# A change to a kernel

A Trainium2 kernel in raw Bass. Each change is traced through the code before it is run; then its result is given, and at the end why.

## The inputs

From the reference program:

~~~python
D_MODEL = 1024
BATCH = 1
SEQ = 512
DEPTH = 1
GRID_W = 64
CTX_LEN = 256
N_MIXERS = 4
EPS = 1e-6
N_MOD = 6
FNET_GROUPS = 4
FNET_GROUP_DIM = D_MODEL // FNET_GROUPS
NA_HEADS = 16
NA_HEAD_DIM = D_MODEL // NA_HEADS
NA_WIN_ROWS = 8
NA_WIN_COLS = 16
SG_CHUNK = 128
SG_GROUPS = 4
SG_DIM = D_MODEL
SG_GROUP_DIM = SG_DIM // SG_GROUPS
ATT_HEADS = 16
ATT_KV_HEADS = 4
ATT_GROUP = ATT_HEADS // ATT_KV_HEADS
ATT_HEAD_DIM = D_MODEL // ATT_HEADS
ATT_Q_BLOCK = 128
ROPE_THETA = 10000.0
FFN_DIM = 2816
FFN_CONV = 3
CONV_WIDTH = D_MODEL
CONV_K = 3
RET_HEADS = 4
RET_QK_DIM = D_MODEL // RET_HEADS
RET_V_DIM = 2 * RET_QK_DIM
RET_QK = RET_HEADS * RET_QK_DIM
RET_V = RET_HEADS * RET_V_DIM
CHUNK = 128
ROPE_BASE = 10000.0
D_FF = -(-8 * D_MODEL // (3 * 256)) * 256
IN_SIZES = (CONV_WIDTH, CONV_WIDTH, CONV_WIDTH, RET_QK, RET_QK, RET_V, RET_V, D_MODEL, D_MODEL)
N_IN = sum(IN_SIZES)
_drawn_inputs = setup_inputs
def setup_inputs(seed=0):
    out = dict(first_inputs(seed))
    for name, value in second_inputs(seed + 1).items():
        if name != "x":
            out[name + "_2"] = value
    return out
def setup_inputs(seed=0):
    import zlib
    import numpy as np
    out = dict(_drawn_inputs(seed))
    spreads = {}
    factors = {'b_mod': 3.503,
     'g_norm_mix': 8.0,
     'g_norm_ffn': 6.199,
     'b_ffn_conv': 21.598,
     'g_ret_2': 3.775}
    for name, (base, spread) in spreads.items():
        noise = np.random.default_rng([zlib.crc32(name.encode()), seed]).standard_normal(out[name].shape)
        drawn = base * np.exp(spread * noise) if base else spread * noise
        out[name] = jnp.asarray(drawn.astype(out[name].dtype))
    for name, factor in factors.items():
        out[name] = (out[name] * factor).astype(out[name].dtype)
    return out
~~~

## The kernel

This version passes the check below. Parts that the changes do not touch are left out, as marked.

~~~python
from contextlib import ExitStack
import numpy as np
import concourse.bass as bass
from concourse import mybir
P = 128
D = 1024
T = 512
KT = D // P
TT = T // P
FF = 2816
FT = FF // P
GROUP = 256
HEADS, QK, V = 4, 256, 512
QT, VT = QK // P, V // P
EPS = 1e-6
PANEL = 8 * P
RAW, SPLIT = 4, 2
MOD_STEPS = 2
MOD_LOADS = KT // MOD_STEPS
MOD_AFTER = {0: 2, 4: 3, 7: 4}
MOD_DIRECT = (2, 2, 0, 0, 0, 0)
PAIR = 2
QUAD = 4
DOWN = FT // 2
REL = T + (TT - 1) * P
FNET = 0
UP = [FNET + KT, 0]
DN = [UP[0] + PAIR * FT, 0]
MIX = DN[0] + 2 * DOWN
GATE = MIX + 3 * KT
HEAD0 = GATE + 2 * KT
HEAD1 = HEAD0 + 2 * QT + VT + KT + VT
HEADP = 2 * QT + VT + VT + VT
ROUT = HEAD1 + (HEADS - 1) * HEADP
WO = ROUT + VT
UP[1] = WO + KT
DN[1] = UP[1] + PAIR * FT
PANELS = DN[1] + 2 * DOWN
XC, GB, GC, WQ, WK, WV, GSW, GA, GR = np.cumsum([0, D, D, D, D, D, 2 * D, 2 * D, D]).tolist()
VECTORS = [("c", KT), ("b_mod", 6 * KT), ("g_norm_mix", KT),
# ... lines 41 to 47 left out
COLS = _n
EARLY = AT["g_norm_ffn"]
S_XR, S_DFT, S_DFTD, S_U = 0, 8, 12, 14
S_CONV, S_RET, S_MERGE, S_Q, S_K, S_V, S_S = 0, 0, 4, 8, 10, 12, 16
# ... lines 52 to 65 left out
def build(nc, t, out):
    F32, F32R = mybir.dt.float32, mybir.dt.float32r
    ALU, ACT = mybir.AluOpType, mybir.ActivationFunctionType
    MUL, ADD, SUB = ALU.mult, ALU.add, ALU.subtract
    ds = bass.ds
    ctx = ExitStack()
    with ctx:
        def sb(name, shape, dt=F32):
            return ctx.enter_context(nc.sbuf_tensor(name, shape, dt))
        def sem(name):
            return ctx.enter_context(nc.semaphore(name))
        res = sb("res", [P, KT, T])
        act_hi, act_lo = sb("act_hi", [P, KT, T], F32R), sb("act_lo", [P, KT, T], F32R)
# ... lines 79 to 87 left out
        mod = sb("mod", [P, 6 * KT])
# ... lines 89 to 93 left out
        ps = ctx.enter_context(nc.psum_tensor("ps", [P, 8, T], F32))
        early = tmp[:, 4, :]
        dec, silu_c, gain_mix, shift_dc, udc = (early[:, EARLY + 8 * i:EARLY + 8 * (i + 1)] for i in range(5))
# ... lines 97 to 102 left out
        tmp_flat = tmp[:, :, :].rearrange("p s t -> p (s t)")
        tmp_wide = tmp[:, 5:7, :].rearrange("p s t -> p (s t)")[:, 0:REL]
        def col(name, i=0):
            return cols[:, ds(i + AT[name] - EARLY, 1)]
        def early_cols(name, i, n):
            return early[:, AT[name] + i:AT[name] + i + n]
        def late_cols(name, n):
            return cols[:, AT[name] - EARLY:AT[name] - EARLY + n]
        def u_tile(m):
            return tmp[:, 0, :] if m == 0 else ps[:, m % 7, :]
        def f32(ap):
            return ap.bitcast(F32)
        def mod_place(c, k):
            if c == 1:
                return k - KT // 2 if k >= KT // 2 else None
            return k if c == 0 else (k + KT // 2) % KT
        def mod_weights(c, k, n=1):
            at = mod_place(c, k)
            return modw_res[:, k:k + n, :] if at is None else modw[:, at:at + n, :]
        def mod_loaded(c, k):
            at = mod_place(c, k)
            if at is None:
                return modw_res_loaded[k // MOD_STEPS], 16
            before = [b for b in range(c) if any(mod_place(b, j) == at for j in range(KT))]
            return modw_loaded[at // MOD_STEPS], 16 * (len(before) + 1)
        def mod_acc(c):
            first = 2 if c in (1, 3) else 5
            return tmp_flat[:, first * T:first * T + D - MOD_DIRECT[c] * P]
        x_loaded = [sem(f"x_loaded{i}") for i in range(TT)]
        early_loaded, dft_loaded, dftd_loaded, cols_loaded, dec_loaded = sem("early_loaded"), sem("dft_loaded"), sem("dftd_loaded"), sem("cols_loaded"), sem("dec_loaded")
        rope_loaded, ident_loaded, xt_loaded, rel_loaded = sem("rope_loaded"), sem("ident_loaded"), sem("xt_loaded"), sem("rel_loaded")
        modw_loaded = [sem(f"modw_loaded{i}") for i in range(MOD_LOADS)]
        modw_res_loaded = [sem(f"modw_res_loaded{i}") for i in range(MOD_LOADS // 2)]
        raw_loaded = [sem(f"raw_loaded{i}") for i in range(RAW)]
        dft_hi_made, dft_split = sem("dft_hi_made"), sem("dft_split")
        hi_made, split_done, panel_used = sem("hi_made"), sem("split_done"), sem("panel_used")
        consts_set = sem("consts_set")
        chain, act_chain = sem("chain"), sem("act_chain")
        silu_c_made, x_squared, x_std, x_rstd = sem("silu_c_made"), sem("x_squared"), sem("x_std"), sem("x_rstd")
        xr_hi_made, xr_made = sem("xr_hi_made"), sem("xr_made")
        lg_exp, lg_made = sem("lg_exp"), sem("lg_made")
        mod_step, mod_direct, mod_summed, u_scale_made, gate2_made = (
            sem(n) for n in ("mod_step", "mod_direct", "mod_summed", "u_scale_made", "gate2_made"))
        res_scaled, sums_ready, o_recip = sem("res_scaled"), sem("sums_ready"), sem("o_recip")
        u_done, u0_copied, u_hi_made, u_made = sem("u_done"), sem("u0_copied"), sem("u_hi_made"), sem("u_made")
        f_ready, f_done, f_q_copied, f_made, f_hi_made = sem("f_ready"), sem("f_done"), sem("f_q_copied"), sem("f_made"), sem("f_hi_made")
        act_ready = sem("act_ready")
        fnet_done, fnet_free = sem("fnet_done"), sem("fnet_free")
        res_squared, squares_added = sem("res_squared"), sem("squares_added")
        norm_summed, norm_std, norm_rstd = sem("norm_summed"), sem("norm_std"), sem("norm_rstd")
        norm_spread, normed, norm_hi_made = sem("norm_spread"), sem("normed"), sem("norm_hi_made")
        up_done, conv_step, silu_made, prod_made, prod_hi_made, wide_ready = (
            [sem(f"{n}{f}") for f in range(2)]
            for n in ("up_done", "conv_step", "silu_made", "prod_made", "prod_hi_made", "wide_ready"))
        dn_done, dn_free = [sem("dn_done0"), sem("dn_done1")], [sem("dn_free0"), sem("dn_free1")]
# ... lines 158 to 175 left out
        def _(sp):
            def view(w, k):
                return w.rearrange("(k p) n -> p k n", k=k)
            w_up = view(t["w_ffn_up"], KT)
            w_in = view(t["w_in_2"], KT)
            w_out_r = t["w_r_out_2"].rearrange("(h k p) n -> p h k n", h=HEADS, k=VT)
            def panel(p, slot, src, blocks, first=False):
                if not first:
                    sp.wait_ge(split_done, p - RAW + 1)
                dst = raw[:, slot, :].rearrange("p (k n) -> p k n", k=blocks)
                sp.dma_start(dst, src).then_inc(raw_loaded[slot], 16)
            def mod_chunk(c):
                for k in range(0, KT, MOD_STEPS):
                    at = mod_place(c, k)
                    if at is None:
                        sp.wait_ge(xr_made, TT)
                        sp.wait_ge(xr_hi_made, TT)
                    before = [(b, j) for b in range(c) for j in range(KT) if at is not None and mod_place(b, j) == at]
                    if before:
                        b, j = before[-1]
                        sp.wait_ge(mod_step, b * KT + j + MOD_STEPS)
                        if MOD_DIRECT[b]:
                            sp.wait_ge(mod_direct, sum(n > 0 for n in MOD_DIRECT[:b + 1]))
                    sp.dma_start(mod_weights(c, k, MOD_STEPS), view(t["w_mod"], KT)[:, k:k + MOD_STEPS, c * D:(c + 1) * D]
                                 ).then_inc(mod_loaded(c, k)[0], 16)
            w_fnet = view(t["w_fnet_out"], KT)
            def fnet_panel(m):
                panel(FNET + m, m % RAW, w_fnet[:, :, m * P:(m + 1) * P], KT, first=m < RAW)
            sp.dma_start(early[:, 0:EARLY], t["columns"][:, 0:EARLY]).then_inc(early_loaded, 16)
            sp.dma_start(raw[:, 0:2, :].rearrange("p s n -> p (s n)").rearrange("p (k n) -> p k n", k=TT),
                         view(t["dft_tokens"], TT)).then_inc(dft_loaded, 16)
            for a in range(TT):
                sp.dma_start(x_tok[:, a, :], t["x"][a * P:(a + 1) * P, :]).then_inc(x_loaded[a], 16)
            mod_chunk(0)
            mod_chunk(1)
            sp.dma_start(raw[:, 2, :].rearrange("p (k n) -> p k n", k=2), view(t["dft_features"], 2)).then_inc(dftd_loaded, 16)
            sp.wait_ge(dft_split, 2)
            fnet_panel(0)
            fnet_panel(1)
            mod_chunk(2)
            sp.dma_start(cols[:, :], t["columns"][:, EARLY:]).then_inc(cols_loaded, 16)
            sp.dma_start(ident[:, :], t["identity"]).then_inc(ident_loaded, 16)
            sp.dma_start(dec, t["decays"]).then_inc(dec_loaded, 16)
            sp.wait_ge(mod_step, KT + KT // 2)
            sp.wait_ge(mod_direct, 2)
            sp.dma_start(res[:, :, :], view(t["x_t"], KT)).then_inc(xt_loaded, 16)
            sp.wait_ge(dft_split, 3)
            fnet_panel(2)
            fnet_panel(3)
            mod_chunk(3)
            fnet_panel(4)
            fnet_panel(5)
            mod_chunk(4)
            fnet_panel(6)
            fnet_panel(7)
            sp.dma_start(rope[:, :, :], t["rope"].rearrange("s p n -> p s n")).then_inc(rope_loaded, 16)
            def up_panels(f, j, u):
                base = UP[f] + PAIR * j
                slot = (UP[f] + PAIR * u) % RAW
                if f == 0:
                    g, v = w_up[:, :, ds(j * P, P)], w_up[:, :, ds(j * P + FF, P)]
                else:
                    g, v = (view(t[n], KT)[:, :, ds(j * P, P)] for n in ("w_ff_gate_2", "w_ff_up_2"))
                panel(base, slot, g, KT)
                panel(base + 1, (slot + 1) % RAW, v, KT)
            def ffn_panels(f, w_down, peel=0):
                for j in range(peel):
                    up_panels(f, j, j % 2)
                if peel:
                    mod_chunk(5)
                with sp.Fori(peel // 2, FT // 2) as i:
                    for u in range(2):
# ... lines 248 to 261 left out
            def rel_table(h):
                if isinstance(h, int):
                    assert h == 0
                else:
                    sp.wait_ge(s_decayed, h * TT)
                sp.dma_start(decay[:, :], t["relative"]).then_inc(rel_loaded, 16)
            def head_projections(h, base, b0):
                for u in range(2 * QT):
                    src = w_in[:, :, ds(h * QK + (WQ, WK)[u // QT] + (u % QT) * P, P)]
                    panel(base + u, (b0 + u) % RAW, src, KT)
                for u in range(VT):
                    src = w_in[:, 2 * u:2 * u + 2, ds(h * V + WV, V)]
                    panel(base + 2 * QT + u, (b0 + u) % RAW, src, 2)
            def head_gate(h, base, b0):
                for u in range(VT):
                    panel(base + u, (b0 + u) % RAW, w_in[:, :, ds(h * V + GSW + u * P, P)], KT)
            def ret_out(h, base, b0):
                for u in range(VT):
                    if isinstance(h, int):
                        src = w_out_r[:, h, :, 2 * u * P:2 * (u + 1) * P]
                    else:
                        src = w_out_r[:, ds(h, 1), :, 2 * u * P:2 * (u + 1) * P].rearrange("p h k n -> p (h k) n")
                    panel(base + u, (b0 + u) % RAW, src, VT)
# ... lines 285 to 302 left out
            for m in range(KT):
                sp.wait_ge(out_made, m + 1)
                sp.dma_start(out[m * P:(m + 1) * P, :], gates[:, m, :]).then_inc(out_stored, 16)
            sp.wait_ge(out_stored, 16 * KT)
        @block.gpsimd
        def _(pool):
# ... lines 309 to 312 left out
            for n, (slots, s0) in enumerate((((0, 1), S_DFT), ((1, 2), S_DFT + 2), ((2, 3), S_DFTD))):
# ... lines 314 to 319 left out
                nc.gpsimd.tensor_tensor(dst_lo, src, f32(dst_hi), SUB).then_inc(dft_split, 1)
            def split(p, slot, two, loads, first=False):
                pool.wait_ge(raw_loaded[slot], loads)
                if not first:
                    pool.wait_ge(panel_used, p - SPLIT + 1)
                nc.gpsimd.tensor_tensor(w_hi[:, two, 0:1], raw[:, slot, 0:1], zero[:, :], ADD)
                nc.gpsimd.tensor_scalar(w_hi[:, two, 1:], raw[:, slot, 1:], 1.0, 0.0, MUL, ADD).then_inc(hi_made, 1)
                pool.wait_ge(hi_made, p + 1)
                nc.gpsimd.tensor_tensor(w_lo[:, two, :], raw[:, slot, :], f32(w_hi[:, two, :]), SUB).then_inc(split_done, 1)
            for p in range(RAW):
                split(p, p, p % SPLIT, 16, first=p < SPLIT)
                if p == SPLIT - 1:
                    for m in range(KT):
                        pool.wait_ge(f_hi_made, m + 1)
                        nc.gpsimd.tensor_tensor(act_lo[:, m, :], tmp[:, 1 + 2 * (m % 2), :], f32(act_hi[:, m, :]), SUB
                                                ).then_inc(f_ready, 1)
            with pool.Fori(1, PANELS // RAW) as i:
                for u in range(RAW):
                    split(i * RAW + u, u, u % SPLIT, i * 16 + 16)
        @block.tensor
        def _(pe):
            mm = nc.tensor.matmul
            def product(o, w, wl, a, al, start, stop, opens=False):
                ins = mm(o, w, a, start=start, stop=False)
                if opens:
                    ins.then_inc(panel_used, 1)
                mm(o, wl, a, start=False, stop=False)
                return mm(o, w, al, start=False, stop=stop)
            def w_block(two, b, n=P):
                return w_hi[:, two, b * n:(b + 1) * n], w_lo[:, two, b * n:(b + 1) * n]
            def tile(o, p, two, a_hi, a_lo, ready=None, k=KT, part=0, parts=1):
                if part == 0:
                    pe.wait_ge(split_done, p + 1)
                for b in range(k):
                    if ready:
                        pe.wait_ge(ready[0], ready[1] + b + 1)
                    ins = product(o, *w_block(two, parts * b + part), a_hi[:, b, :], a_lo[:, b, :], b == 0, b == k - 1,
                                  opens=not (isinstance(p, int) and p == 0) and part == 0 and b == 0)
                return ins
            def dft_tokens(tiles):
                for k in range(TT):
                    if tiles[0] == 0:
                        pe.wait_ge(xr_made, k + 1)
                    for m in tiles:
                        ins = product(ps[:, m % 7, :], xr_hi[:, k, m * P:(m + 1) * P], xr_lo[:, k, m * P:(m + 1) * P],
                                      wide_hi[:, S_DFT + k, :], wide_lo[:, S_DFT + k, :], k == 0, k == TT - 1)
                        if k == TT - 1:
                            ins.then_inc(u_done, 1)
            def mod_blocks(c):
                for k in range(0, KT, MOD_STEPS):
                    pe.wait_ge(*mod_loaded(c, k))
                for u in range(KT - MOD_DIRECT[c], KT):
                    for k in range(KT):
                        ins = mm(ps[:, 7, c * KT + u:c * KT + u + 1], mod_weights(c, k)[:, 0, u * P:(u + 1) * P],
                                 silu_c[:, k:k + 1], start=k == 0, stop=k == KT - 1)
                ins.then_inc(mod_direct, 1)
            def mod_sums(c):
                pe.wait_ge(mod_step, KT * (c + 1))
                for u in range(KT - MOD_DIRECT[c]):
                    ins = mm(ps[:, 7, c * KT + u:c * KT + u + 1], mod_acc(c)[:, u * P:(u + 1) * P], ones[:, 0:1],
                             start=True, stop=True)
                ins.then_inc(mod_summed, 1)
            pe.wait_ge(dft_split, 2)
            pe.wait_ge(consts_set, 3)
            dft_tokens(range(4))
            dft_tokens([4])
            pe.wait_ge(silu_c_made, 1)
            mod_blocks(0)
            dft_tokens([5])
            dft_tokens([6])
            mod_sums(0)
            pe.wait_ge(u0_copied, 1)
            dft_tokens([7])
            mod_blocks(1)
            mod_sums(1)
            pe.wait_ge(dft_split, 3)
            half = T // 2
            for m in range(KT):
                if m < 3:
                    pe.wait_ge(u_made, 2 * m + 3)
                else:
                    pe.wait_ge(f_made, 3 * (m - 2))
                pe.wait_ge(u_made, m // 2 * 2 + 2)
                g, e = m // 2, m % 2
                for part, (c0, n) in enumerate(((0, half + 2), (half, half))):
                    for k in range(2):
                        sl = slice(part * GROUP + e * P, part * GROUP + (e + 1) * P)
                        ins = product(ps[:, 1 + 2 * (m % 3) + part, 0:n], wide_hi[:, S_DFTD + k, sl], wide_lo[:, S_DFTD + k, sl],
                                      wide_hi[:, S_U + 2 * g + k, c0:c0 + n], wide_lo[:, S_U + 2 * g + k, c0:c0 + n],
                                      k == 0, k == 1)
                ins.then_inc(f_done, 1)
            pe.wait_ge(f_made, 3 * KT)
            for m in range(KT):
                if m >= 4:
                    pe.wait_ge(fnet_free, m - 3)
                tile(ps[:, m % 4, :], FNET + m, m % 2, act_hi, act_lo, (f_ready, 0) if m == 0 else None
                     ).then_inc(fnet_done, 1)
                if m in MOD_AFTER:
                    mod_sums(MOD_AFTER[m])
            def norm(n, sums, spreads, bank_sum, banks, s_in, n_in, s_sum, s_rstd, n_rstd, s_out):
                pe.wait_ge(s_in, n_in)
                for i, sq in enumerate(sums):
                    for a in range(TT):
                        ins = mm(ps[:, bank_sum, TT * i + a:TT * i + a + 1], sq[:, a * P:(a + 1) * P], ones[:, 0:1],
                                 start=True, stop=True)
                ins.then_inc(s_sum, 1)
                pe.wait_ge(s_rstd, n_rstd)
                for i, diag in enumerate(spreads):
                    for a in range(TT):
                        ins = mm(ps[:, banks[i], a * P:(a + 1) * P], ones[:, :], diag[:, a * P:(a + 1) * P],
                                 start=True, stop=True)
                ins.then_inc(s_out, 1)
            def ffn_up(f, act_base):
                def pair(j, u, first=False):
                    if not first:
                        pe.wait_ge(prod_made[f], j - 1)
                    for s in range(PAIR):
                        tile(ps[:, 2 * u + s, :], j * PAIR + UP[f] + s, s, act_hi, act_lo,
                             (act_ready, act_base) if first and u + s == 0 else None).then_inc(up_done[f], 1)
                for j in range(2):
                    pair(j, j, first=True)
                with pe.Fori(1, FT // 2) as i:
                    for u in range(2):
                        pair(i * 2 + u, u)
            def down_panel(f, q, k, two, p, order, start=False, stop=False, a0=None):
                pe.wait_ge(split_done, p + 1)
                if q == 0:
                    pe.wait_ge(wide_ready[f], k * 2 + 2)
                for n, (o, c) in enumerate(order):
                    a_hi, a_lo = (w[:, k * 2 + c, :] for w in (wide_hi, wide_lo))
                    ins = product(ps[:, 4 * q + o, :], *w_block(two, c * QUAD + o), a_hi, a_lo, start and c == 0, stop and c == 1,
                                  opens=n == 0)
                    if stop and c == 1:
                        ins.then_inc(dn_done[f], 1)
            def ffn_down(f):
                pe.wait_ge(prod_made[f], FT)
                by_c = [(o, c) for c in range(2) for o in range(QUAD)]
                by_o = [(o, c) for o in range(QUAD) for c in range(2)]
                for q in range(2):
                    p = DN[f] + q * DOWN
                    if f == 0 and q == 1:
                        mod_sums(5)
                        pe.wait_ge(gate2_made, 1)
                    down_panel(f, q, 0, p % 2, p, by_c, start=True)
                    with pe.Fori(0, (DOWN - 3) // 2) as i:
                        for u in range(2):
                            down_panel(f, q, i * 2 + u + 1, (p + 1 + u) % 2, i * 2 + p + 1 + u, by_c)
                    down_panel(f, q, DOWN - 2, (p + DOWN - 2) % 2, p + DOWN - 2, by_c)
                    down_panel(f, q, DOWN - 1, (p + DOWN - 1) % 2, p + DOWN - 1, by_o, stop=True)
            norm(0, [tmp[:, 0, :]], [tmp[:, 2, :]], 4, [5], squares_added, KT - 1, norm_summed, norm_rstd, 1, norm_spread)
            ffn_up(0, 0)
            ffn_down(0)
            norm(1, [tmp[:, 0, :], tmp[:, 1, :]], [tmp[:, 3, :], tmp[:, 4, :]], 0, [1, 2],
                 squares_added, 2 * (KT - 1), norm_summed, norm_rstd, 2, norm_spread)
            def conv_tiles(j, u, first=False):
                if not first:
                    pe.wait_ge(mix_free, j - 1)
                for s in range(3):
                    tile(ps[:, (3 + 3 * u + s) % 8, :], j * 3 + MIX + s, (u + s) % 2, act_hi, act_lo,
                         (act_ready, KT) if first and u + s == 0 else None).then_inc(mix_done, 1)
            for j in range(2):
                conv_tiles(j, j, first=True)
            with pe.Fori(1, KT // 2) as i:
                for u in range(2):
                    conv_tiles(i * 2 + u, u)
            pe.wait_ge(mix_free, KT - 1)
            for g in range(4):
                tile(ps[:, 1 + g, :], GATE + g, g % 2, act_hi, act_lo).then_inc(gate_done, 1)
            with pe.Fori(1, 2 * KT // 4) as i:
                for u in range(4):
                    pe.wait_ge(gate_free, i * 4 + u - 3)
                    tile(ps[:, 1 + u, :], i * 4 + GATE + u, u % 2, act_hi, act_lo).then_inc(gate_done, 1)
            pe.wait_ge(mix_free, KT)
            pe.wait_ge(gate_free, 2 * KT)
            def head_projections(h, base):
                for u in range(2 * QT):
                    if u == 2 * QT - 1 and not isinstance(h, int):
                        pe.wait_ge(ret_made, h * VT)
                    tile(ps[:, u, :], base + u, u % 2, act_hi, act_lo).then_inc(qk_done, 1)
                for u in range(VT):
                    p = base + 2 * QT + u
# ... lines 501 to 509 left out
            def scores(h):
                pe.wait_ge(rot_ready, h * 2 * QT + 2 * QT)
                for a in range(TT):
                    sl = slice(a * P, (a + 1) * P)
                    for k in range(QT):
                        ins = product(ps[:, a, :], wide_hi[:, S_K + k, sl], wide_lo[:, S_K + k, sl],
                                      wide_hi[:, S_Q + k, :], wide_lo[:, S_Q + k, :], k == 0, k == QT - 1)
                    ins.then_inc(s_done, 1)
            def attend(h):
                pe.wait_ge(v_ready, h * TT + TT)
                for e in range(VT):
                    sl = slice(e * P, (e + 1) * P)
                    for k in range(TT):
                        if e == 0:
                            pe.wait_ge(s_ready, h * TT + k + 1)
                        ins = product(ps[:, 4 + e, :], wide_hi[:, S_V + k, sl], wide_lo[:, S_V + k, sl],
                                      wide_hi[:, S_S + k, :], wide_lo[:, S_S + k, :], k == 0, k == TT - 1)
                    ins.then_inc(o_done, 1)
            def head_gate(h, base):
                pe.wait_ge(mid_free, h * KT + KT)
                for e in range(VT):
                    if e >= 2:
                        pe.wait_ge(gsw_silu, h * VT + e - 1)
                    tile(ps[:, e % 2, :], base + e, e % 2, act_hi, act_lo).then_inc(gsw_done, 1)
                    if e == 0:
                        pe.wait_ge(o_added, h * (VT - 1) + VT - 1)
# ... lines 536 to 561 left out
            for m in range(KT):
# ... lines 563 to 566 left out
                tile(ps[:, m % 4, :], HEAD0 + 2 * QT + VT + m, m % 2, wide_hi[:, S_CONV:S_CONV + KT, :],
                     wide_lo[:, S_CONV:S_CONV + KT, :], (mix_ready, 0) if m == 0 else None).then_inc(mid_done, 1)
            attend(0)
            head_gate(0, HEAD1 - VT)
# ... lines 571 to 579 left out
            for m in range(KT):
                if m >= 4:
                    pe.wait_ge(wo_free, m - 3)
                tile(ps[:, 4 + m % 4, :], WO + m, m % 2, wide_hi[:, S_MERGE:S_MERGE + KT, :], wide_lo[:, S_MERGE:S_MERGE + KT, :],
                     (merge_ready, 0) if m == 0 else None).then_inc(wo_done, 1)
            norm(2, [tmp[:, 0, :]], [tmp[:, 2, :]], 4, [5], squares_added, 3 * (KT - 1), norm_summed, norm_rstd, 3, norm_spread)
            ffn_up(1, 2 * KT)
# ... lines 587 to 589 left out
        def _(act):
            do = nc.scalar.activation
            def hi_of(dst, src, made, **how):
                do(dst, src, ACT.Identity, **how).then_inc(made, 1)
            act.wait_ge(early_loaded, 16)
            do(silu_c, early_cols("c", 0, KT), ACT.Silu).then_inc(silu_c_made, 1)
            act.wait_ge(consts_set, 3)
            do(small[:, 6, 0:1], eps[:, :], ACT.Sqrt)
            def x_squares(a):
                act.wait_ge(x_loaded[a], 16)
                if a:
                    act.wait_ge(x_squared, a)
                do(tmp[:, 0:2, :].rearrange("p s t -> p (s t)"), x_tok[:, a, :], ACT.Square,
                   accum_out=small[:, 0, a:a + 1]).then_inc(x_squared, 1)
                act.wait_ge(x_squared, a + 1)
                do(small[:, 1, a:a + 1], small[:, 0, a:a + 1], ACT.Sqrt, scale=1.0 / D, bias=eps[:, :]).then_inc(x_std, 1)
            def x_hi(a):
                act.wait_ge(x_rstd, a + 1)
                hi_of(xr_hi[:, a, :], x_tok[:, a, :], xr_hi_made, scale=small[:, 2, a:a + 1])
# ... lines 609 to 617 left out
            do(tmp[:, 0, :], ps[:, 0, :], ACT.Identity).then_inc(u0_copied, 1)
            act.wait_ge(u_scale_made, 3)
            do(wide_hi[:, S_U:S_U + KT, 0:1], udc.rearrange("p (k o) -> p k o", o=1), ACT.Identity)
            for m in range(KT):
                hi_of(wide_hi[:, S_U + m, 1:T], u_tile(m)[:, 1:T], u_hi_made, scale=gain_mix[:, m:m + 1])
            def f_hi(m):
                act.wait_ge(f_made, 3 * (m + 1))
                hi_of(act_hi[:, m, :], tmp[:, 1 + 2 * (m % 2), :], f_hi_made)
# ... lines 626 to 637 left out
            def squares(n, free, two=False):
                do(small[:, 6, 0:1], eps[:, :], ACT.Sqrt)
                for m in range(KT):
                    act.wait_ge(free, m + 1)
                    if m >= 2:
                        act.wait_ge(squares_added, n * (KT - 1) + m - 1)
                    if two:
                        do(tmp[:, 1 if m == 0 else 3, :], res[:, m, :], ACT.Square, scale=col("g_final", m))
                    do(tmp[:, 0 if m == 0 else 2 if two else 1, :], res[:, m, :], ACT.Square).then_inc(res_squared, 1)
            def norm_hi(n, shift=False):
                act.wait_ge(norm_summed, n + 1)
                bank = (4, 0, 4, 0)[n]
                do(small[:, 0, :], ps[:, bank, 0:TT], ACT.Sqrt, scale=1.0 / D, bias=eps[:, :]).then_inc(norm_std, 1)
                if n == 1:
                    act.wait_ge(sums_ready, 1)
                    do(small[:, 3, :], small[:, 2, :], ACT.Sqrt, scale=1.0 / D, bias=eps[:, :]).then_inc(norm_std, 1)
                if n < 3:
                    for k in range(KT):
                        act.wait_ge(normed, n * KT + k + 1)
                        hi_of(act_hi[:, k, :], tmp[:, 5 + k % 2, :], norm_hi_made,
                              **({"bias": mod[:, 3 * KT + k:3 * KT + k + 1]} if shift else {}))
            def ffn_gate(f):
                def pair(j, u):
                    if f == 0:
                        act.wait_ge(conv_step[f], j * 3 + 3)
                        do(tmp[:, 1, :], tmp[:, 0, :], ACT.Silu).then_inc(silu_made[f], 1)
                    else:
                        act.wait_ge(up_done[f], j * 2 + 1)
                        do(tmp[:, 1, :], ps[:, 2 * u, :], ACT.Silu).then_inc(silu_made[f], 1)
                    act.wait_ge(prod_made[f], j + 1)
                    do(wide_hi[:, j, :], tmp[:, 2, :], ACT.Identity
                       ).then_inc(prod_hi_made[f], 1)
# ... lines 670 to 712 left out
                def gate(e):
                    act.wait_ge(gsw_done, h * VT + e + 1)
                    do(tmp[:, e, :], ps[:, e % 2, :], ACT.Silu).then_inc(gsw_silu, 1)
                def ret_hi(e):
                    act.wait_ge(ret_made, h * VT + e + 1)
                    hi_of(wide_hi[:, S_RET + e, :], tmp[:, e, :], ret_hi_made)
# ... lines 719 to 740 left out
        def _(dve):
            tt, ts, stt = nc.vector.tensor_tensor, nc.vector.tensor_scalar, nc.vector.scalar_tensor_tensor
            links = [0]
            def link(ins):
                links[0] += 1
                ins.then_inc(chain, 1)
                dve.wait_ge(chain, links[0])
            def lo_of(dst, src, hi, made, ready, n):
                dve.wait_ge(made, n)
                tt(dst, src, f32(hi), SUB).then_inc(ready, 1)
            def x_rstds(a):
                dve.wait_ge(x_std, a + 1)
                nc.vector.reciprocal(small[:, 2, a:a + 1], small[:, 1, a:a + 1]).then_inc(x_rstd, 1)
            def x_lo(a):
                dve.wait_ge(x_rstd, a + 1)
                dve.wait_ge(xr_hi_made, a + 1)
                stt(out=xr_lo[:, a, :], in0=x_tok[:, a, :], scalar=small[:, 2, a:a + 1], in1=f32(xr_hi[:, a, :]),
                    op0=MUL, op1=SUB).then_inc(xr_made, 1)
            x_rstds(0)
            x_lo(0)
            x_rstds(1)
            x_rstds(2)
            x_lo(1)
            x_rstds(3)
            x_lo(2)
            x_lo(3)
            def mod_chunk(c):
                if c == 2:
                    dve.wait_ge(mod_summed, 1)
                acc = mod_acc(c)
                for k in range(KT):
                    w = mod_weights(c, k)[:, 0, 0:D - MOD_DIRECT[c] * P]
                    if k % MOD_STEPS == 0:
                        dve.wait_ge(*mod_loaded(c, k))
                    if k == 0:
                        ts(acc, w, silu_c[:, 0:1], None, MUL).then_inc(mod_step, 1)
                    else:
                        dve.wait_ge(mod_step, KT * c + k)
                        stt(out=acc, in0=w, scalar=silu_c[:, k:k + 1], in1=acc, op0=MUL, op1=ADD).then_inc(mod_step, 1)
            def mod_columns(c0, c1):
                s = slice(c0 * KT, c1 * KT)
                b = early_cols("b_mod", c0 * KT, (c1 - c0) * KT)
                dve.wait_ge(mod_summed, c1)
                return tt(mod[:, s], ps[:, 7, s], b, ADD)
            dve.wait_ge(silu_c_made, 1)
            mod_chunk(0)
            mod_chunk(1)
            link(mod_columns(0, 2))
            stt(out=gain_mix, in0=mod[:, KT:2 * KT], scalar=1.0, in1=early_cols("g_norm_mix", 0, KT),
                op0=ADD, op1=MUL).then_inc(u_scale_made, 1)
            ts(shift_dc, mod[:, 0:KT], float(T), None, MUL).then_inc(u_scale_made, 1)
            dve.wait_ge(u_scale_made, 2)
            dve.wait_ge(u_done, KT)
            dve.wait_ge(u0_copied, 1)
            nc.vector.tensor_copy(udc[:, 0:1], tmp[:, 0, 0:1])
            nc.vector.tensor_copy(udc[:, 1:7].rearrange("p (k o) -> p k o", o=1), ps[:, 1:7, 0:1])
            link(nc.vector.tensor_copy(udc[:, 7:8], ps[:, 0, 0:1]))
            link(tt(udc, udc, gain_mix, MUL))
            tt(udc, udc, shift_dc, ADD).then_inc(u_scale_made, 1)
            for m in range(KT):
                dve.wait_ge(u_hi_made, m + 1)
                if m == 0:
                    dve.wait_ge(u_scale_made, 3)
                    tt(wide_lo[:, S_U:S_U + KT, 0:1], udc.rearrange("p (k o) -> p k o", o=1), f32(wide_hi[:, S_U:S_U + KT, 0:1]), SUB)
                stt(out=wide_lo[:, S_U + m, 1:T], in0=u_tile(m)[:, 1:T], scalar=gain_mix[:, m:m + 1],
                    in1=f32(wide_hi[:, S_U + m, 1:T]), op0=MUL, op1=SUB).then_inc(u_made, 1)
            half = T // 2
            for m in range(KT):
                even, odd, f = ps[:, 1 + 2 * (m % 3), :], tmp[:, 2 * (m % 2), :], tmp[:, 1 + 2 * (m % 2), :]
                if m >= 2:
                    dve.wait_ge(f_ready, m - 1)
                dve.wait_ge(f_q_copied, m + 1)
                tt(f[:, 1:half], even[:, 1:half], odd[:, 1:half], SUB).then_inc(f_made, 1)
                tt(f[:, T - 1:half:-1], even[:, 1:half], odd[:, 1:half], ADD).then_inc(f_made, 1)
                nc.vector.tensor_copy(f[:, 0:half + 1:half], even[:, 0:half + 1:half]).then_inc(f_made, 1)
            mod_chunk(2)
            link(mod_columns(2, 3))
            dve.wait_ge(cols_loaded, 16)
            link(tt(gain_12[:, :], late_cols("g_final", KT), late_cols("g_mix_2", KT), MUL))
            def add_squares(n, m, two=False):
                if m:
                    dve.wait_ge(res_squared, n * KT + m + 1)
                    if two:
                        tt(tmp[:, 1, :], tmp[:, 1, :], tmp[:, 3, :], ADD)
                    tt(tmp[:, 0, :], tmp[:, 0, :], tmp[:, 2 if two else 1, :], ADD).then_inc(squares_added, 1)
                    dve.wait_ge(squares_added, n * (KT - 1) + m)
            dve.wait_ge(xt_loaded, 16)
            for m in range(KT):
                dve.wait_ge(fnet_done, m + 1)
                stt(out=res[:, m, :], in0=ps[:, m % 4, :], scalar=mod[:, 2 * KT + m:2 * KT + m + 1], in1=res[:, m, :],
                    op0=MUL, op1=ADD).then_inc(fnet_free, 1)
                if m == 0:
                    dve.wait_ge(f_ready, KT)
                    mod_chunk(3)
                if m == 2:
                    mod_chunk(4)
                if m:
                    add_squares(0, m - 1)
            add_squares(0, KT - 1)
            link(mod_columns(3, 5))
            link(stt(out=gain_ffn[:, :], in0=mod[:, 4 * KT:5 * KT], scalar=1.0,
                     in1=late_cols("g_norm_ffn", KT), op0=ADD, op1=MUL))
            def diag(dst, rstd, done=None):
                for a in range(TT):
                    ins = ts(dst[:, a * P:(a + 1) * P], ident[:, :], rstd[:, a:a + 1], None, MUL)
                return ins.then_inc(done, 1) if done else ins
            dve.wait_ge(ident_loaded, 16)
            def norm(n, gain, shift=False):
                dve.wait_ge(norm_std, n + 1 + (n > 1))
                if n:
                    dve.wait_ge(norm_rstd, n)
                link(nc.vector.reciprocal(small[:, 1, :], small[:, 0, :]))
                if n == 1:
                    link(tt(small[:, 4, :], small[:, 1, :], small[:, 1, :], MUL))
                    tt(small[:, 2, :], small[:, 4, :], ps[:, 0, TT:2 * TT], MUL).then_inc(sums_ready, 1)
                    dve.wait_ge(norm_std, 3)
                    link(nc.vector.reciprocal(small[:, 5, :], small[:, 3, :]))
                    link(tt(small[:, 6, :], small[:, 5, :], small[:, 1, :], MUL))
                    diag(tmp[:, 3, :], small[:, 6, :])
                    diag(tmp[:, 4, :], small[:, 1, :], norm_rstd)
                else:
                    diag(tmp[:, 2, :], small[:, 1, :], norm_rstd)
                dve.wait_ge(norm_spread, n + 1)
                spread = ps[:, (5, 1, 5, 1)[n], :]
                for k in range(KT + 1):
                    if k < KT:
                        dst = tmp[:, 5 + k % 2, :] if n < 3 else gates[:, k, :]
                        if n < 3 and k >= 2:
                            dve.wait_ge(act_ready, n * KT + k - 1)
                        stt(out=dst, in0=res[:, k, :], scalar=gain(k), in1=spread, op0=MUL, op1=MUL
                            ).then_inc(normed if n < 3 else out_made, 1)
                    if k == 0 or n == 3:
                        continue
                    k -= 1
                    dve.wait_ge(norm_hi_made, n * KT + k + 1)
                    hi = f32(act_hi[:, k, :])
                    if shift:
                        stt(out=act_lo[:, k, :], in0=tmp[:, 5 + k % 2, :], scalar=mod[:, 3 * KT + k:3 * KT + k + 1], in1=hi,
                            op0=ADD, op1=SUB).then_inc(act_ready, 1)
                    else:
                        tt(act_lo[:, k, :], tmp[:, 5 + k % 2, :], hi, SUB).then_inc(act_ready, 1)
            def ffn_product(f):
                def pair(j, u):
                    dve.wait_ge(up_done[f], j * 2 + 2 - (f == 0))
                    if f == 0:
                        g = ps[:, 2 * u, :]
                        w = [col("w_ffn_conv", j + FT * i) for i in range(3)]
                        c = tmp[:, 0, :]
                        ts(c, g, w[1], col("b_ffn_conv", j), MUL, ADD).then_inc(conv_step[f], 1)
                        dve.wait_ge(conv_step[f], j * 3 + 1)
                        stt(out=c[:, 1:T], in0=g[:, 0:T - 1], scalar=w[0], in1=c[:, 1:T], op0=MUL, op1=ADD).then_inc(conv_step[f], 1)
                        dve.wait_ge(conv_step[f], j * 3 + 2)
                        stt(out=c[:, 0:T - 1], in0=g[:, 1:T], scalar=w[2], in1=c[:, 0:T - 1], op0=MUL, op1=ADD).then_inc(conv_step[f], 1)
                        dve.wait_ge(up_done[f], j * 2 + 2)
                    dve.wait_ge(silu_made[f], j + 1)
                    tt(tmp[:, 2, :], ps[:, 2 * u + 1, :], tmp[:, 1, :], MUL).then_inc(prod_made[f], 1)
                    hi, lo = (w[:, j, :] for w in (wide_hi, wide_lo))
                    lo_of(lo, tmp[:, 2, :], hi, prod_hi_made[f], wide_ready[f], j + 1)
                    dve.wait_ge(wide_ready[f], j + 1)
                with dve.Fori(0, FT // 2) as i:
                    for u in range(2):
                        pair(i * 2 + u, u)
            norm(0, lambda k: gain_ffn[:, k:k + 1], shift=True)
            ffn_product(0)
            mod_chunk(5)
            mod_columns(5, 6).then_inc(gate2_made, 1)
            dve.wait_ge(gate2_made, 1)
            dve.wait_ge(lg_exp, 1)
            u, s, s2, p = (lgt[:, i, :] for i in (1, 2, 3, 4))
            link(ts(s, u, 2.0, None, ADD))
            link(nc.vector.reciprocal(s2, s))
            link(tt(s, u, s2, MUL))
            link(tt(s2, s, s, MUL))
            link(ts(p, s2, 1.0 / 17, None, MUL))
            for n in (15, 13, 11, 9, 7, 5, 3):
                link(stt(out=p, in0=p, scalar=1.0 / n, in1=s2, op0=ADD, op1=MUL))
            link(stt(out=p, in0=p, scalar=1.0, in1=s, op0=ADD, op1=MUL))
            link(ts(s, dec, 0.0, None, ALU.min))
            link(stt(out=lg[:, :], in0=p, scalar=-2.0, in1=s, op0=MUL, op1=ADD))
            link(ts(lg[:, HEADS:], lg[:, HEADS:], -1.0, None, MUL))
            for m in range(KT):
                dve.wait_ge(dn_done[0], m + 1)
                stt(out=res[:, m, :], in0=ps[:, m, :], scalar=mod[:, 5 * KT + m:5 * KT + m + 1], in1=res[:, m, :],
                    op0=MUL, op1=ADD).then_inc(dn_free[0], 1)
                if m:
                    add_squares(1, m - 1, two=True)
            add_squares(1, KT - 1, two=True)
            norm(1, lambda k: gain_12[:, k:k + 1])
            for k in range(KT):
                stt(out=res[:, k, :], in0=res[:, k, :], scalar=col("g_final", k), in1=ps[:, 2, :], op0=MUL, op1=MUL
                    ).then_inc(res_scaled, 1)
            with dve.Fori(0, KT // 2) as i:
                for u in range(2):
# ... lines 934 to 940 left out
                    dve.wait_ge(mix_step, j * 4 + 1)
                    ts(c, g, w[1], None, MUL).then_inc(mix_step, 1)
                    dve.wait_ge(mix_step, j * 4 + 2)
                    stt(out=c[:, 1:T], in0=g[:, 0:T - 1], scalar=w[0], in1=c[:, 1:T], op0=MUL, op1=ADD).then_inc(mix_step, 1)
                    dve.wait_ge(mix_step, j * 4 + 3)
                    stt(out=c[:, 0:T - 1], in0=g[:, 1:T], scalar=w[2], in1=c[:, 0:T - 1], op0=MUL, op1=ADD).then_inc(mix_step, 1)
                    dve.wait_ge(mix_step, j * 4 + 4)
                    tt(tmp[:, 3, :], gb, c, MUL).then_inc(mix_free, 1)
# ... lines 949 to 1008 left out
                def gated(e):
                    dve.wait_ge(gsw_silu, h * VT + e + 1)
                    stt(out=tmp[:, e, :], in0=ps[:, 4 + e, :], scalar=col("g_ret_2", h * VT + e), in1=tmp[:, e, :],
                        op0=MUL, op1=MUL).then_inc(o_gated, 1)
                def scaled(e):
                    dve.wait_ge(o_spread, h + 1)
                    dve.wait_ge(o_gated, h * VT + e + 1)
                    tt(tmp[:, e, :], tmp[:, e, :], ps[:, 3, :], MUL).then_inc(ret_made, 1)
                def ret_lo(e):
                    lo_of(wide_lo[:, S_RET + e, :], tmp[:, e, :], wide_hi[:, S_RET + e, :], ret_hi_made, ret_ready, h * VT + e + 1)
# ... lines 1019 to 1030 left out
            def merge(h, last=False):
                dve.wait_ge(ret_ready, h * VT + VT)
                dve.wait_ge(s_ready, h * TT + (TT if last else 2 * TT))
                for m in range(KT):
                    if m >= 2:
                        dve.wait_ge(mid_added, h * KT + m - 1)
                    dve.wait_ge(mid_done, (h + 1) * KT + m + 1)
                    tt(tmp[:, m % 2, :], ps[:, m % 4, :], gates[:, KT + m, :], MUL).then_inc(mid_free, 1)
                    dve.wait_ge(mid_free, (h + 1) * KT + m + 1)
                    tt(gates[:, m, :], gates[:, m, :], tmp[:, m % 2, :], ADD).then_inc(mid_added, 1)
                    if last:
                        lo_of(wide_lo[:, S_MERGE + m, :], gates[:, m, :], wide_hi[:, S_MERGE + m, :], merge_hi_made, merge_ready, m + 1)
# ... lines 1043 to 1050 left out
            for m in range(KT):
                dve.wait_ge(wo_done, m + 1)
                tt(res[:, m, :], ps[:, 4 + m % 4, :], res[:, m, :], ADD).then_inc(wo_free, 1)
                if m:
                    add_squares(2, m - 1)
# ... lines 1056 to 1058 left out
            for m in range(KT):
                dve.wait_ge(dn_done[1], m + 1)
                tt(res[:, m, :], ps[:, m, :], res[:, m, :], ADD).then_inc(dn_free[1], 1)
                if m:
                    add_squares(3, m - 1)
            add_squares(3, KT - 1)
            norm(3, lambda k: col("g_final_2", k))
def kernel(**inputs):
# ... lines 1067 to 1080 left out
    t = {n: nc.dram_tensor(f"in_{n}", v.shape, F32, kind="ExternalInput").ap() for n, v in arrays.items()}
    out = nc.dram_tensor("out", (D, T), F32, kind="ExternalOutput").ap()
# ... lines 1083 to 1086 left out
~~~

## The check

Each version is built for the chip and then run in the instruction-level simulator with its race detector on. The run must end, and the outputs must be finite and agree with the reference within bounds. A version can fail by a data race, a semaphore race, a deadlock, NaN or inf, wrong values, a read of memory that it has not written, or a refusal by the build. The simulator fills memory that was never written with NaN and refuses most reads of bytes that still belong to an earlier tile.

## Change 1, to the kernel above

~~~diff
--- before.py
+++ after.py
@@ -17,8 +17,7 @@
 RAW, SPLIT = 4, 2
 MOD_STEPS = 2
 MOD_LOADS = KT // MOD_STEPS
-MOD_AFTER = {0: 2, 4: 3, 7: 4}
-MOD_DIRECT = (2, 2, 0, 0, 0, 0)
+MOD_AFTER = {2: 2, 4: 3, 7: 4}
 PAIR = 2
 QUAD = 4
 DOWN = FT // 2
@@ -127,7 +126,7 @@
             return modw_loaded[at // MOD_STEPS], 16 * (len(before) + 1)
         def mod_acc(c):
             first = 2 if c in (1, 3) else 5
-            return tmp_flat[:, first * T:first * T + D - MOD_DIRECT[c] * P]
+            return tmp_flat[:, first * T:first * T + D]
         x_loaded = [sem(f"x_loaded{i}") for i in range(TT)]
         early_loaded, dft_loaded, dftd_loaded, cols_loaded, dec_loaded = sem("early_loaded"), sem("dft_loaded"), sem("dftd_loaded"), sem("cols_loaded"), sem("dec_loaded")
         rope_loaded, ident_loaded, xt_loaded, rel_loaded = sem("rope_loaded"), sem("ident_loaded"), sem("xt_loaded"), sem("rel_loaded")
@@ -141,8 +140,8 @@
         silu_c_made, x_squared, x_std, x_rstd = sem("silu_c_made"), sem("x_squared"), sem("x_std"), sem("x_rstd")
         xr_hi_made, xr_made = sem("xr_hi_made"), sem("xr_made")
         lg_exp, lg_made = sem("lg_exp"), sem("lg_made")
-        mod_step, mod_direct, mod_summed, u_scale_made, gate2_made = (
-            sem(n) for n in ("mod_step", "mod_direct", "mod_summed", "u_scale_made", "gate2_made"))
+        mod_step, mod_summed, mod_read, u_scale_made = (
+            sem(n) for n in ("mod_step", "mod_summed", "mod_read", "u_scale_made"))
         res_scaled, sums_ready, o_recip = sem("res_scaled"), sem("sums_ready"), sem("o_recip")
         u_done, u0_copied, u_hi_made, u_made = sem("u_done"), sem("u0_copied"), sem("u_hi_made"), sem("u_made")
         f_ready, f_done, f_q_copied, f_made, f_hi_made = sem("f_ready"), sem("f_done"), sem("f_q_copied"), sem("f_made"), sem("f_hi_made")
@@ -194,8 +193,6 @@
                     if before:
                         b, j = before[-1]
                         sp.wait_ge(mod_step, b * KT + j + MOD_STEPS)
-                        if MOD_DIRECT[b]:
-                            sp.wait_ge(mod_direct, sum(n > 0 for n in MOD_DIRECT[:b + 1]))
                     sp.dma_start(mod_weights(c, k, MOD_STEPS), view(t["w_mod"], KT)[:, k:k + MOD_STEPS, c * D:(c + 1) * D]
                                  ).then_inc(mod_loaded(c, k)[0], 16)
             w_fnet = view(t["w_fnet_out"], KT)
@@ -217,7 +214,6 @@
             sp.dma_start(ident[:, :], t["identity"]).then_inc(ident_loaded, 16)
             sp.dma_start(dec, t["decays"]).then_inc(dec_loaded, 16)
             sp.wait_ge(mod_step, KT + KT // 2)
-            sp.wait_ge(mod_direct, 2)
             sp.dma_start(res[:, :, :], view(t["x_t"], KT)).then_inc(xt_loaded, 16)
             sp.wait_ge(dft_split, 3)
             fnet_panel(2)
@@ -365,17 +361,11 @@
                                       wide_hi[:, S_DFT + k, :], wide_lo[:, S_DFT + k, :], k == 0, k == TT - 1)
                         if k == TT - 1:
                             ins.then_inc(u_done, 1)
-            def mod_blocks(c):
-                for k in range(0, KT, MOD_STEPS):
-                    pe.wait_ge(*mod_loaded(c, k))
-                for u in range(KT - MOD_DIRECT[c], KT):
-                    for k in range(KT):
-                        ins = mm(ps[:, 7, c * KT + u:c * KT + u + 1], mod_weights(c, k)[:, 0, u * P:(u + 1) * P],
-                                 silu_c[:, k:k + 1], start=k == 0, stop=k == KT - 1)
-                ins.then_inc(mod_direct, 1)
             def mod_sums(c):
                 pe.wait_ge(mod_step, KT * (c + 1))
-                for u in range(KT - MOD_DIRECT[c]):
+                if c in (2, 3, 5):
+                    pe.wait_ge(mod_read, {2: 1, 3: 2, 5: 3}[c])
+                for u in range(KT):
                     ins = mm(ps[:, 7, c * KT + u:c * KT + u + 1], mod_acc(c)[:, u * P:(u + 1) * P], ones[:, 0:1],
                              start=True, stop=True)
                 ins.then_inc(mod_summed, 1)
@@ -383,14 +373,11 @@
             pe.wait_ge(consts_set, 3)
             dft_tokens(range(4))
             dft_tokens([4])
-            pe.wait_ge(silu_c_made, 1)
-            mod_blocks(0)
             dft_tokens([5])
             dft_tokens([6])
             mod_sums(0)
             pe.wait_ge(u0_copied, 1)
             dft_tokens([7])
-            mod_blocks(1)
             mod_sums(1)
             pe.wait_ge(dft_split, 3)
             half = T // 2
@@ -410,9 +397,9 @@
                 ins.then_inc(f_done, 1)
             pe.wait_ge(f_made, 3 * KT)
             for m in range(KT):
-                if m >= 4:
-                    pe.wait_ge(fnet_free, m - 3)
-                tile(ps[:, m % 4, :], FNET + m, m % 2, act_hi, act_lo, (f_ready, 0) if m == 0 else None
+                if m == 7:
+                    pe.wait_ge(fnet_free, 1)
+                tile(ps[:, m % 7, :], FNET + m, m % 2, act_hi, act_lo, (f_ready, 0) if m == 0 else None
                      ).then_inc(fnet_done, 1)
                 if m in MOD_AFTER:
                     mod_sums(MOD_AFTER[m])
@@ -459,7 +446,7 @@
                     p = DN[f] + q * DOWN
                     if f == 0 and q == 1:
                         mod_sums(5)
-                        pe.wait_ge(gate2_made, 1)
+                        pe.wait_ge(mod_read, 4)
                     down_panel(f, q, 0, p % 2, p, by_c, start=True)
                     with pe.Fori(0, (DOWN - 3) // 2) as i:
                         for u in range(2):
@@ -769,7 +756,7 @@
                     dve.wait_ge(mod_summed, 1)
                 acc = mod_acc(c)
                 for k in range(KT):
-                    w = mod_weights(c, k)[:, 0, 0:D - MOD_DIRECT[c] * P]
+                    w = mod_weights(c, k)[:, 0, 0:D]
                     if k % MOD_STEPS == 0:
                         dve.wait_ge(*mod_loaded(c, k))
                     if k == 0:
@@ -781,11 +768,12 @@
                 s = slice(c0 * KT, c1 * KT)
                 b = early_cols("b_mod", c0 * KT, (c1 - c0) * KT)
                 dve.wait_ge(mod_summed, c1)
-                return tt(mod[:, s], ps[:, 7, s], b, ADD)
+                tt(mod[:, s], ps[:, 7, s], b, ADD).then_inc(mod_read, 1)
+                dve.wait_ge(mod_read, {2: 1, 3: 2, 5: 3, 6: 4}[c1])
             dve.wait_ge(silu_c_made, 1)
             mod_chunk(0)
             mod_chunk(1)
-            link(mod_columns(0, 2))
+            mod_columns(0, 2)
             stt(out=gain_mix, in0=mod[:, KT:2 * KT], scalar=1.0, in1=early_cols("g_norm_mix", 0, KT),
                 op0=ADD, op1=MUL).then_inc(u_scale_made, 1)
             ts(shift_dc, mod[:, 0:KT], float(T), None, MUL).then_inc(u_scale_made, 1)
@@ -814,7 +802,9 @@
                 tt(f[:, T - 1:half:-1], even[:, 1:half], odd[:, 1:half], ADD).then_inc(f_made, 1)
                 nc.vector.tensor_copy(f[:, 0:half + 1:half], even[:, 0:half + 1:half]).then_inc(f_made, 1)
             mod_chunk(2)
-            link(mod_columns(2, 3))
+            dve.wait_ge(f_ready, KT)
+            mod_chunk(3)
+            mod_columns(2, 3)
             dve.wait_ge(cols_loaded, 16)
             link(tt(gain_12[:, :], late_cols("g_final", KT), late_cols("g_mix_2", KT), MUL))
             def add_squares(n, m, two=False):
@@ -827,17 +817,14 @@
             dve.wait_ge(xt_loaded, 16)
             for m in range(KT):
                 dve.wait_ge(fnet_done, m + 1)
-                stt(out=res[:, m, :], in0=ps[:, m % 4, :], scalar=mod[:, 2 * KT + m:2 * KT + m + 1], in1=res[:, m, :],
+                stt(out=res[:, m, :], in0=ps[:, m % 7, :], scalar=mod[:, 2 * KT + m:2 * KT + m + 1], in1=res[:, m, :],
                     op0=MUL, op1=ADD).then_inc(fnet_free, 1)
-                if m == 0:
-                    dve.wait_ge(f_ready, KT)
-                    mod_chunk(3)
+                if m:
+                    add_squares(0, m - 1)
                 if m == 2:
                     mod_chunk(4)
-                if m:
-                    add_squares(0, m - 1)
             add_squares(0, KT - 1)
-            link(mod_columns(3, 5))
+            mod_columns(3, 5)
             link(stt(out=gain_ffn[:, :], in0=mod[:, 4 * KT:5 * KT], scalar=1.0,
                      in1=late_cols("g_norm_ffn", KT), op0=ADD, op1=MUL))
             def diag(dst, rstd, done=None):
@@ -903,8 +890,7 @@
             norm(0, lambda k: gain_ffn[:, k:k + 1], shift=True)
             ffn_product(0)
             mod_chunk(5)
-            mod_columns(5, 6).then_inc(gate2_made, 1)
-            dve.wait_ge(gate2_made, 1)
+            mod_columns(5, 6)
             dve.wait_ge(lg_exp, 1)
             u, s, s2, p = (lgt[:, i, :] for i in (1, 2, 3, 4))
             link(ts(s, u, 2.0, None, ADD))
~~~

### Trace

1. Hunks in order.
 - `MOD_AFTER` becomes `{2: 2, 4: 3, 7: 4}` and `MOD_DIRECT` goes.
 - `mod_acc` is always `D` wide: `tmp` slots 2-3 for c 1 and 3, slots 5-6 otherwise.
 - Semaphores `mod_direct` and `gate2_made` go; `mod_read` arrives.
 - SP loses its `mod_direct` waits in `mod_chunk` and before the `x_t` DMA into `res`.
 - PE loses `mod_blocks` and its `silu_c_made` wait; `mod_sums` covers all 8 blocks and waits on `mod_read` for c 2, 3, 5.
 - FNET tiles use bank `m % 7`, with one `fnet_free` wait at m 7.
 - `ffn_down` waits `mod_read` 4.
 - DVE: full-width `w`; `mod_columns` increments and waits `mod_read`; `mod_chunk(3)` moves ahead of `mod_columns(2, 3)`; in the residual loop `add_squares` comes before `mod_chunk(4)`.

2. Width of `mod_acc`. Slots are 512 floats, so c=0 covers floats 2560..3583 and c=1 covers 1024..2047. Before, 768 were used, leaving the second halves of slots 6 and 3 untouched. Does anyone hold those halves then? `x_squares` writes slots 0-1, `early` is slot 4, `u_tile(0)` is slot 0. Slots 2-3 as f buffers come later, behind `f_q_copied`. Some alias definitions are left out (97 to 102), so nothing further is claimed there. The operand `mod_weights(c, k)[:, 0, 0:D]` is 1024 wide, as chunks 2 to 5 had it already, with the same shape as `acc`. Each byte of `acc` is first written by the `ts` at k=0.

3. Does `mod_sums` cover all columns that `mod_blocks` once made? For c=0, u=0..7 writes bank 7 columns 0..7; for c=1, columns 8..15. `mod_columns(0, 2)` reads 0..15 after `mod_summed` 2. Each is a single matmul with `start=True`, so the bank-wide clearing of bits loses nothing: by the Trainium skill's PSUM page only bits are cleared, and no group remains open in bank 7. `ones` is covered by `pe.wait_ge(consts_set, 3)`, and `silu_c` is now read by DVE alone, behind `dve.wait_ge(silu_c_made, 1)`.

4. Removed `mod_direct` waits on SP. Chunk 2 at k=4 lands in place 0, last held by (1, 4): the wait is `mod_step` 8+4+2 = 14, meaning DVE has finished chunk 1's k 4 and 5. PE no longer reads weights, so DVE is the only reader. The `x_t` DMA needs `modw_res` (chunk 1, k 0..3) consumed: `mod_step` 12 says exactly that, since each later step waits for the previous one. Could the old wait also have guarded PE's reads of `xr_hi`, as it came after `dft_tokens([7])`? The constants `S_XR, S_DFT` = 0, 8 place xr in eight slots of the wide buffers, not in `res`. `x_tok` readers are behind `xr_made` and `xr_hi_made` before the `modw_res` load. The wait went with its reader.

5. Bank 7 between PE and DVE. `mod_sums(2)` waits `mod_read` 1, raised by `mod_columns(0, 2)`. `mod_sums(3)` waits 2, raised by `mod_columns(2, 3)`. `mod_sums(4)` has no wait; can DVE be reading then? The next read, `mod_columns(3, 5)`, waits `mod_summed` 5, which `mod_sums(4)` itself raises last. `mod_sums(5)` waits 3, and down-phase bank 7 (q=1, o=3) waits 4. Only DVE increments `mod_read`, one at a time with a wait after each, so no threshold can be met by another increment. `mod_columns(0, 2)`, `(2, 3)` and `(3, 5)` were formerly wrapped in `link`, and `mod_columns(5, 6)` had `gate2_made`; now `dve.wait_ge(mod_read, {2: 1, 3: 2, 5: 3, 6: 4}[c1])` serves the same read-after-write on `mod`. `links[0]` counts itself, so fewer links shift no printed threshold.

6. FNET banks. m=0..6 take banks 0..6 and m=7 takes bank 0. Are banks 1..6 free of the f phase? Its last trips were m=5 (banks 5, 6), m=6 (1, 2), m=7 (3, 4). `pe.wait_ge(f_made, 24)` precedes the loop: DVE's last even-bank read raised it, and it followed `f_q_copied` 8 for the odd-bank copies. Bank 0 held u tile 7, read by ACT and by DVE before `u_made` 8; DVE reaches f only afterwards. At m=7 `fnet_free` 1 is the read of bank 0 by m=0. DVE reads `m % 7`, matching. Norm 0 then writes banks 4 and 5: it waits `squares_added` 7, whose last add waits `res_squared` 8, which ACT raises after `fnet_free` 8. All bank reads are done.

7. Can the moved `mod_chunk(3)` and `mod_columns(2, 3)` deadlock? DVE finishes chunk 2 (`mod_step` 24), waits `f_ready` 8, then runs chunk 3.
 - `f_ready` comes from the pool after splits 0 and 1, and needs `f_hi_made` from ACT, which needs `f_made` already raised.
 - SP loads chunk 3 after panels 2 and 3, waiting on `mod_step` up to 24. No FNET output is needed.
 - PE runs tiles 0, 1, 2 without `fnet_free`. Panel 2's split waits `panel_used` 1, raised when tile 1 opens; its raw slot is loaded before chunk 3. Then `mod_sums(2)` needs 24 and `mod_read` 1, both past, and raises `mod_summed` 3.
 - DVE gets through `mod_columns(2, 3)`; PE meanwhile does tile 3 and tile 4, and `mod_sums(3)` gets `mod_step` 32 and `mod_read` 2.
 - SP's panel 4 needs `split_done` 1, and `mod_chunk(4)` on SP needs `mod_step` 32 at most. Panels 6 and 7 follow.
 - DVE's residual m=0..2 need `fnet_done` 3, present. PE's m=7 needs `fnet_free` 1. `mod_sums(4)` needs `mod_step` 40: chunk 4 ran after m=2.
 The order has a way through at every point.

8. Accumulator slots. Chunk 3 overwrites slots 2-3: the f tiles there were read by ACT and pool before `f_ready` 8, and chunk 1's sums preceded the f matmuls on PE, whose `f_done` leads to f. The TensorE page states that matmuls complete in program order. Chunk 2 writes slots 5-6 after `mod_summed` 1. Chunk 4 overwrites slots 5-6: was `mod_sums(2)` done reading? DVE passed `mod_summed` 3 in `mod_columns(2, 3)` before the loop. Norm 0's diag into slot 2 and its `tmp[:, 5 + k % 2, :]` come after `mod_columns(3, 5)`, so sums 3 and 4 are finished. Chunk 5 is later still.

9. Reordered `add_squares`. m=1 calls index 0, which does nothing. m=2 calls index 1: waits `res_squared` 2; ACT's square 1 needs `fnet_free` 2 and no `squares_added`. ACT's square 2 needs `squares_added` 1, which now arrives before chunk 4. Last, m=7 calls index 6, then index 7 after the loop: seven increments, as `KT - 1` expects. ACT's squares use slots 0 and 1 while chunks 3 and 4 use 2-3 and 5-6, so they are disjoint.

10. Stale names: printed lines show no remaining `MOD_DIRECT`, `mod_direct` or `gate2_made` after the diff. Lines partly left out (`ffn_panels`, `head`, `kernel`, `tables` among them) cannot be judged.

11. Weighing: no fault was met. The riskiest access is chunk 4's overwrite of slots 5-6 while PE might still sum chunk 2 there, closed by `dve.wait_ge(mod_summed, c1)` in `mod_columns(2, 3)`; next is bank 7, closed by `mod_read`. The residual doubt is the wider accumulators of chunks 0 and 1 against unseen aliases. The forecast is a pass.

Verdict before the run: it passes the check (chance of passing: 88 in 100).

### Result

The version passed the check.

## Why change 1 passed

A near version failed with a data race:

~~~text
PsumBankConflict: PSUM bank conflict (core 0): PE WRITE(ps) and the earlier DVE READ(ps) both use PSUM bank 7, partitions 0-31, and nothing orders them: the earlier instruction is DVE instruction #82 and engine PE is only synchronized with DVE instructions through #81.
Prior Instruction I-5407 : DVE TensorTensor wait:S[mod_summed]>=3 out=[dt.float32@mod_set+16:[[48, 128], [1, 8]]] in=[dt.float32@ps_set+3600:[[4096, 128], [1, 8]], dt.float32@tmp_set+2072:[[3584, 128], [1, 8]]] op=AluOpType.add  update:S[chain]++1
[cut]
~~~

From that version to this one (the hunks that bear on the fault; 3 others are left out):

~~~diff
--- before.py
+++ after.py
@@ -141,6 +141,6 @@
         xr_hi_made, xr_made = sem("xr_hi_made"), sem("xr_made")
         lg_exp, lg_made = sem("lg_exp"), sem("lg_made")
-        mod_step, mod_summed, u_scale_made, gate2_made = (
-            sem(n) for n in ("mod_step", "mod_summed", "u_scale_made", "gate2_made"))
+        mod_step, mod_summed, mod_read, u_scale_made = (
+            sem(n) for n in ("mod_step", "mod_summed", "mod_read", "u_scale_made"))
         res_scaled, sums_ready, o_recip = sem("res_scaled"), sem("sums_ready"), sem("o_recip")
         u_done, u0_copied, u_hi_made, u_made = sem("u_done"), sem("u0_copied"), sem("u_hi_made"), sem("u_made")
@@ -364,4 +364,6 @@
             def mod_sums(c):
                 pe.wait_ge(mod_step, KT * (c + 1))
+                if c in (2, 3, 5):
+                    pe.wait_ge(mod_read, {2: 1, 3: 2, 5: 3}[c])
                 for u in range(KT):
                     ins = mm(ps[:, 7, c * KT + u:c * KT + u + 1], mod_acc(c)[:, u * P:(u + 1) * P], ones[:, 0:1],
@@ -767,9 +769,10 @@
                 b = early_cols("b_mod", c0 * KT, (c1 - c0) * KT)
                 dve.wait_ge(mod_summed, c1)
-                return tt(mod[:, s], ps[:, 7, s], b, ADD)
+                tt(mod[:, s], ps[:, 7, s], b, ADD).then_inc(mod_read, 1)
+                dve.wait_ge(mod_read, {2: 1, 3: 2, 5: 3, 6: 4}[c1])
             dve.wait_ge(silu_c_made, 1)
             mod_chunk(0)
             mod_chunk(1)
-            link(mod_columns(0, 2))
+            mod_columns(0, 2)
             stt(out=gain_mix, in0=mod[:, KT:2 * KT], scalar=1.0, in1=early_cols("g_norm_mix", 0, KT),
                 op0=ADD, op1=MUL).then_inc(u_scale_made, 1)
@@ -802,5 +805,5 @@
             dve.wait_ge(f_ready, KT)
             mod_chunk(3)
-            link(mod_columns(2, 3))
+            mod_columns(2, 3)
             dve.wait_ge(cols_loaded, 16)
             link(tt(gain_12[:, :], late_cols("g_final", KT), late_cols("g_mix_2", KT), MUL))
~~~

The easiest place to break is PSUM bank 7 around `mod_sums(3)`. In the starting kernel `link(mod_columns(2, 3))` ran before `mod_chunk(3)`. The PE wait for `mod_step` 32 therefore implied that DVE's read of columns 16 to 23 had finished.

This change runs `mod_chunk(3)` first. `mod_step` 32 now comes before that read, so it no longer covers it. What keeps the bank ordered is `pe.wait_ge(mod_read, {2: 1, 3: 2, 5: 3}[c])`, fed by `tt(mod[:, s], ps[:, 7, s], b, ADD).then_inc(mod_read, 1)`.

The near version has the same move without that semaphore. Its message names the DVE add that waits `mod_summed` 3 and reads `ps_set+3600`, which is 7 × 512 + 16. That is `mod_columns(2, 3)`, DVE instruction #82. PE was synchronized only through #81, likely the last step of chunk 3. The PE write is likely the first matmul of `mod_sums(3)`, though the message prints no PE instruction. In the printed lines the increment on `chain` is awaited by DVE alone.

The rule is in the message, and in the Trainium skill's PSUM page: two engines on one bank and quadrant must be ordered, even at disjoint columns. The simulator pass does not settle the chip; the passing version is not run there.

The trace in hindsight. The forecast was right. Step 5 decided it: "`mod_sums(3)` waits 2, raised by `mod_columns(2, 3)`". It does not say that the move of `mod_chunk(3)` made `mod_step` 32 insufficient, and step 11 ranks this bank second, behind slots 5-6.

Step 8 is false in "the f tiles there were read by ACT and pool" for slot 2: f tiles lie in slots 1 and 3. Step 2's "Slots 2-3 as f buffers" has the same slip. Slot 2 holds `odd`, which DVE itself reads before `f_made`, so the conclusion stands.

Step 4's tie of `modw_res` and `x_tok` to `res`, and step 6's `fnet_free` as ACT's wait, rested on left-out lines. The pass settles, in the simulator, the doubt over wider accumulators and unseen aliases.

To carry over. When a read of a PSUM bank is moved behind work whose semaphore the next writer of that bank and quadrant waits on, check that what the writer waits on still proves the read complete, for example an increment raised by the read itself or by a later compute instruction of the reading engine, even where the columns differ.
